# A change to a kernel

A Trainium2 kernel in raw Bass. Each change is traced through the code before it is run; then its result is given, and at the end why.

## The inputs

From the reference program:

~~~python
D_MODEL = 1024
BATCH = 1
SEQ = 256
DEPTH = 2
GRID_W = 64
CTX_LEN = 256
EPS = 1e-6
N_MOD = 6
HEAD_DIM = 64
N_Q_HEADS = 8
N_KV_HEADS = 2
Q_PER_KV = N_Q_HEADS // N_KV_HEADS
WINDOW = 128
ATTN_BLOCK = 128
BAND = 3 * ATTN_BLOCK
ROPE_BASE = 10000.0
FNET_GROUPS = 4
FNET_GROUP_DIM = 128
FNET_WIDTH = FNET_GROUPS * FNET_GROUP_DIM
HYENA_WIDTH = 512
HYENA_ORDER = 2
SHORT_CONV = 3
FILTER_EMB = 33
FILTER_BANDS = (FILTER_EMB - 1) // 2
FILTER_HIDDEN = 64
DECAY_TARGET = 1e-2
FAST_DECAY_PCT = 0.3
SLOW_DECAY_PCT = 1.5
ATTN_WIDTH = N_Q_HEADS * HEAD_DIM
KV_WIDTH = N_KV_HEADS * HEAD_DIM
N_BRANCHES = 3
Q_OFF = 0
K_OFF = Q_OFF + ATTN_WIDTH
V_OFF = K_OFF + KV_WIDTH
F_OFF = V_OFF + KV_WIDTH
H_OFF = F_OFF + FNET_WIDTH
G_OFF = H_OFF + (HYENA_ORDER + 1) * HYENA_WIDTH
IN_WIDTH = G_OFF + N_BRANCHES * D_MODEL
N_EXPERTS = 16
N_GROUPS = 4
EXPERTS_PER_GROUP = N_EXPERTS // N_GROUPS
TOP_K = 2
EXPERT_FF = 1024
EXPERT_BLOCK = 128
~~~

The reference program's inputs, by name, type and shape:

~~~text
x: float32 [1, 256, 1024]
c: float32 [1, 1024]
ctx: float32 [1, 256, 1024]
c_ctx: float32 [1024]
w_mod: float32 [2, 1024, 6144]
b_mod: float32 [2, 6144]
norm_mix: float32 [2, 1024]
norm_ffn: float32 [2, 1024]
w_in: float32 [2, 1024, 5888]
attn_sink: float32 [2, 8]
conv_w: float32 [2, 3, 1536]
conv_b: float32 [2, 1536]
filt_w1: float32 [2, 33, 64]
filt_b1: float32 [2, 64]
filt_freq: float32 [2, 64]
filt_w2: float32 [2, 64, 64]
filt_b2: float32 [2, 64]
filt_w3: float32 [2, 64, 2048]
hyena_bias: float32 [2, 2, 512]
w_branch_attn: float32 [2, 512, 1024]
w_branch_fnet: float32 [2, 512, 1024]
w_branch_hyena: float32 [2, 512, 1024]
w_out: float32 [2, 1024, 1024]
w_router: float32 [1024, 16]
b_router: float32 [16]
w_exp_gate: float32 [2, 16, 1024, 1024]
w_exp_up: float32 [2, 16, 1024, 1024]
w_exp_down: float32 [2, 16, 1024, 1024]
norm_final: float32 [1024]
~~~

## The kernel

This version passes the check below. Parts that the changes do not touch are left out, as marked.

~~~python
from contextlib import ExitStack
import concourse.bass as bass
from concourse import mybir
F32 = mybir.dt.float32
F32R = mybir.dt.float32r
I32 = mybir.dt.int32
ALU = mybir.AluOpType
ACT = mybir.ActivationFunctionType
AX = mybir.AxisListType
P = 128
D = 1024
KB = D // P
SEQ = 256
DEPTH = 2
# ... lines 15 to 20 left out
CH = 512
# ... lines 22 to 41 left out
C_EXP = C_MASK + 2 * 512
C_END = C_EXP + 64
# ... lines 44 to 49 stand in the diff
    return NH // NKV * g + (j ^ g)
def plan_jobs(l):
    T = tokens_of(l)
    S = list(range(len(T) // 2))
# ... lines 54 to 65 stand in the diff
        job("dve", "in", l, "kv", tb)
    for tb in T:
        job("act", "in", l, "f", tb)
    for tb in range(4):
        job("act", "kT", l, tb)
    for tb in T:
        job("act", "qT", l, tb)
    for s in S:
        for g in range(5):
            if g < 4:
                job("act", "fp", l, s, g)
# ... lines 77 to 95 left out
    for tb in T:
# ... lines 97 to 104 left out
    for tb in T:
        for half in range(2):
# ... lines 107 to 133 left out
def hybrid_kernel(nc, A, out):
# ... lines 135 to 144 left out
    DONE = {n: i + 1 for i, n in enumerate(order)}
    TAKEN, seen = {}, {"act": 0, "dve": 0}
    for n in order:
        seen[taker[n]] += 1
        TAKEN[n] = seen[taker[n]]
# ... lines 150 to 169 left out
        for key, _, _ in mix[n_mix:until]:
# ... lines 171 to 180 left out
    with ctx:
        def sb(name, shape, dt=F32):
            return ctx.enter_context(nc.sbuf_tensor(name, shape, dt))
        def sem(name):
            return ctx.enter_context(nc.semaphore(name))
# ... lines 186 to 191 left out
        hT = sb("hT", [P, KB, 512])
        work_at = -(-nc.sbuf_base // 32) * 32
        work = sb("work", [P, 8192])
        mixed_at = -(-nc.sbuf_base // 32) * 32
        mixed = sb("mixed", [P, 7168])
# ... lines 197 to 213 left out
        made_spectra = [spectra, mixed[:, 0:5120].rearrange("p (o b n) -> p o b n", o=2, b=5)]
# ... lines 215 to 221 left out
        w3 = [mixed[:, at:at + 1024].rearrange("p (o n) -> p o n", o=2) for at in (0, 6144)]
        decay = [t.rearrange("p (i n) -> p i n", i=2) for t in (mixed[:, 1024:2048], work[:, 6144:7168])]
# ... lines 224 to 230 stand in the diff
        B_bc = work[:, 2048:4096].rearrange("p (s n) -> p s n", s=2)
        G_bc = work[:, 4096:6144].rearrange("p (s n) -> p s n", s=2)
        hrow = work[:, 6144:8192].rearrange("p (i n) -> p i n", i=2)
        h2row = [hrow[:, 0, :], hrow[:, 1, :], mixed[:, 4096:5120], mixed[:, 5120:6144]]
        four = work[:, 0:1280]
        P_buf = work[:, 0:3120].rearrange("p (i g n) -> p i g n", i=3, g=2)
        PT = work[:, 3120:5168].rearrange("p (i g k n) -> p i g k n", i=2, g=2, k=4)
        inv_sum = work[:, 5632:6144].rearrange("p (i g n) -> p i g n", i=2, g=2)
        stage = work[:, 0:3072].rearrange("p (i j n) -> p i j n", i=2, j=3)
        Yspec = work[:, 0:4096].rearrange("p (s b n) -> p s b n", s=2, b=4)
        hy_tmp = work[:, 4096:5120].rearrange("p (i n) -> p i n", i=2)
        rope_tmp = work[:, 4096:5120].rearrange("p (i n) -> p i n", i=2)
        krow = work[:, 5120:5632].rearrange("p (t n) -> p t n", t=4)
        conv_w = [mixed[:, at:at + 2048].rearrange("p (j n) -> p j n", j=4) for at in (5120, 3072)]
        qrow = work[:, 6144:8192].rearrange("p (t n) -> p t n", t=4)
        got_a = lent(0, 4096).rearrange("p (i n) -> p i n", i=4)
        got_b = lent(4096, 4096).rearrange("p (i n) -> p i n", i=4)
# ... lines 248 to 257 left out
        hexp = mixed[:, 5120:6144].rearrange("p (i n) -> p i n", i=2)
# ... lines 259 to 299 left out
        w_tok = sb("w_tok", [P, 2, 4])
# ... lines 301 to 308 left out
        x_dram = nc.dram_tensor("x_dram", (P * 2, D), F32, kind="Internal").ap()
# ... lines 310 to 327 left out
        mm_done = sem("mm_done")
        act_took = sem("act_took")
        dve_took = sem("dve_took")
        dve_step = sem("dve_step")
# ... lines 332 to 335 left out
        ab_loaded = sem("ab_loaded")
        g_loaded = sem("g_loaded")
        squared = sem("squared")
        scaled = sem("scaled")
        var_ready = sem("var_ready")
        root_ready = sem("root_ready")
        rows_ready = sem("rows_ready")
        filt_loaded = [sem(f"filt_loaded{i}") for i in range(DEPTH)]
        taps_loaded = [sem(f"taps_loaded{i}") for i in range(DEPTH)]
        four_loaded = sem("four_loaded")
        bias_loaded = sem("bias_loaded")
        sin_in = sem("sin_in")
# ... lines 348 to 354 stand in the diff
        hT_high = sem("hT_high")
        mT_high = sem("mT_high")
# ... lines 357 to 393 left out
        got_loaded = [sem(f"got_loaded{i}") for i in range(4)]
        got_ready = sem("got_ready")
        combined = sem("combined")
# ... lines 397 to 399 left out
        over = [{n: sem(f"over{l}_{n}") for n in ("w", "idx", "xs", "xt", "xe", "gu", "s", "h", "ht", "he", "d", "ys",
                                                  "st", "got", "pace")} for l in range(DEPTH)]
        ctx.enter_context(nc.allow_non_contiguous_dma(reason="small vectors laid along the partitions"))
# ... lines 403 to 409 stand in the diff
            at = 2048 if g else 4608
            return mixed[:, at:at + CH], mixed[:, at + CH:at + 2 * CH]
# ... lines 412 to 463 left out
        def _(sp):
            owner = [None] * N_RAW
            def wait_place(i):
                if owner[i] is not None:
                    sp.wait_ge(owner[i][0], owner[i][1])
            def conv_weights(l, c):
                if c == 2:
                    sp.wait_ge(conv_done, 3 * T_BEFORE[l] + len(tokens_of(l)))
                w, loaded = conv_w[c % 2], convw_loaded[c % 2]
                sp.dma_start(w[:, 0:3, :], A["conv_w"][l, :, c * HY:(c + 1) * HY].partition_broadcast(P)).then_inc(loaded, 16)
                sp.dma_start(w[:, 3, :], A["conv_b"][l, c * HY:(c + 1) * HY].partition_broadcast(P)).then_inc(loaded, 16)
            def conv_rows(l, c, s):
                i = 3 * T_BEFORE[l] + c * len(tokens_of(l)) + 2 * s
                for b in range(2):
                    sp.wait_ge(hp_stored[b], 16 * (i // 2 + 1))
                for tt in range(2):
                    if i >= 2:
                        sp.wait_ge(conv_done, i - 1)
                    for j in range(3):
                        r = tt * P + j
                        sp.dma_start(stage[:, i % 2, j, :], hp_dram[2 * l + s, r:r + P, c * HY:(c + 1) * HY])\
                            .then_inc(stage_loaded[i % 2], 16)
                    i += 1
            for dst, src in filter_weights(0):
                sp.dma_start(dst, src).then_inc(filt_loaded[0], 16)
            for u in range(KB):
                dst, loaded, _ = unit_at(u)
                sp.dma_start(dst, unit_src(u)).then_inc(loaded, 16)
                if u == 1:
                    for to, w in tap_weights(0):
                        sp.dma_start(to, w).then_inc(taps_loaded[0], 16)
                if u == 3:
                    sp.dma_start(const[:, :], A["k_const"]).then_inc(const_loaded, 16)
            owner[3] = (unit_used, 1)
            n = 0
            for l in range(DEPTH):
                until = layer_start[l + 1] if l + 1 < DEPTH else len(mix)
                while n < until:
                    key, src, last = mix[n]
# ... lines 503 to 508 left out
                    for half in range(2):
                        wait_place(2 * s + half)
                        part = slice(half * k2, (half + 1) * k2)
                        sp.dma_start(dst[:, part, :], src[:, part, :]).then_inc(slot_loaded[2 * s + half], 16)
# ... lines 513 to 516 left out
                    if key[0] == "in":
                        seqs = range(len(tokens_of(l)) // 2)
                        if key[2] == "x1":
                            sp.wait_ge(mm_done, DONE[("hT", l, 0, 0, 0)])
                            if l == 0:
                                sp.wait_ge(mod_stored, 64)
                                sp.wait_ge(zero_stored, 64)
                            conv_weights(l, 0)
                            for o in range(2):
                                sp.wait_ge(spec_stored[o], 16 * (l + 1))
# ... lines 527 to 535 left out
                def load(e, p):
                    i = position(e, p) % N_RAW
                    if isinstance(e, int) and e == 0 and p < N_RAW:
                        wait_place(i)
                        if i // 2 == 2:
                            sp.wait_ge(mm_done, DONE[("o", l, 1, tokens_of(l)[-1])])
                    else:
                        sp.wait_ge(lo_done, ready_at(e, p) + (l * PER_LAYER - N_RAW))
# ... lines 544 to 559 left out
                with sp.If(busiest > P):
# ... lines 561 to 573 left out
                    sp.wait_ge(o["d"], NE * OVER_BLOCKS[l])
            sp.wait_ge(final_ready, 1)
            sp.dma_start(out[0, 0:P, :], final_rows[:, 0, :]).then_inc(out_stored, 16)
            sp.wait_ge(final_ready, 2)
            sp.dma_start(out[0, P:2 * P, :], final_rows[:, 1, :]).then_inc(out_stored, 16)
            sp.wait_ge(out_stored, 32)
        @block.gpsimd
        def _(pool):
            def rows_of(l, j):
                return mod_dram[l, :, j, :].partition_broadcast(P)
# ... lines 584 to 627 left out
            pool.dma_start(B_bc, rows_of(0, 0)).then_inc(ab_loaded, 16)
            pool.dma_start(A_bc, rows_of(0, 1)).then_inc(ab_loaded, 16)
            def store_spectra(l):
                for o in range(2):
                    pool.wait_ge(dve_took, TAKEN[("fk", l, o, 4)])
                    pool.dma_start(spec_dram[l, :, o * 5 * HY:(o + 1) * 5 * HY],
                                   made_spectra[l][:, o, :, :].rearrange("p b n -> p (b n)")).then_inc(spec_stored[o], 16)
            store_spectra(0)
# ... lines 636 to 644 stand in the diff
                    pool.wait_ge(spec_stored[o], 16 * (l + 1))
                pool.dma_start(spectra.rearrange("p o b n -> p (o b n)"), spec_dram[l]).then_inc(spec_loaded, 16)
                u0, u1 = UNITS_BEFORE[l + 1], UNITS_BEFORE[l + 2]
                pool.wait_ge(mm_done, DONE[("qT", l, T[-1])])
                load_unit(l, u0)
                pool.wait_ge(mm_done, DONE[("fy", l, len(T) // 2 - 1, 3)])
                pool.dma_start(hy_bias, A["hyena_bias"][l].partition_broadcast(P)).then_inc(bias_loaded, 16)
                pool.wait_ge(mm_done, DONE[("pv", l, T[-1], NH // NKV - 1)])
                bias_rows(u0 // KB)
                pool.wait_ge(y_ready, 2 * (T_BEFORE[l] + len(T)))
                pool.wait_ge(mm_done, DONE[("c", l, 1, len(T) // 2 - 1, 1)])
                if l:
                    pool.dma_start(G_bc, rows_of(l, 2)).then_inc(g_loaded, 16)
                for u in range(u0 + 1, u1):
# ... lines 659 to 661 left out
                    if u > u0 + KB and u % KB == 3:
                        pool.wait_ge(mod_stored, 64 * (u // KB))
                        bias_rows(u // KB)
                        if l == 0 and u // KB == 2:
                            pool.dma_start(G_bc, rows_of(l, 2)).then_inc(g_loaded, 16)
                pool.wait_ge(mm_done, DONE[("g", l, 2, 1, T[-1])])
# ... lines 668 to 674 left out
                pool.dma_start(B_bc, rows_of(l, 3)).then_inc(ab_loaded, 16)
                pool.dma_start(A_bc, rows_of(l, 4)).then_inc(ab_loaded, 16)
                for k, tb in enumerate(T):
                    if k == len(T) - 1:
                        pool.wait_ge(dve_took, TAKEN[("o", l, 1, T[-1])])
                        pool.dma_start(G_bc, rows_of(l, 5)).then_inc(g_loaded, 16)
                    pool.wait_ge(rows_ready, ROWS_AT[l, 1] + k + 1)
                    pool.dma_start(h2_of[l][tb * P:(tb + 1) * P, :], h2row[k]).then_inc(h2_stored[k % 2], 16)
# ... lines 683 to 687 left out
                pool.wait_ge(scattered, 16 * 2 * (T_BEFORE[l] + len(T)))
# ... lines 689 to 693 left out
                for b in range(2):
                    pool.wait_ge(h2_stored[b], 16 * (T_BEFORE[l] + len(T)) // 2)
                if l + 1 < DEPTH:
                    pool.wait_ge(dve_took, TAKEN[("tot", l)])
# ... lines 698 to 716 left out
                pool.wait_ge(dve_took, TAKEN[("tot", l)])
# ... lines 718 to 737 left out
                for k, tb in enumerate(T):
                    for i2, got in ((0, got_a), (1, got_b)):
                        pool.indirect_dma_start(got[:, k, :], None, ys_dram[:, :],
                                                bass.IndirectOffsetOnAxis(ap=idx_tok[:, i2, tb:tb + 1], axis=0),
                                                bounds_check=P * NE - 1, oob_is_err=False).then_inc(got_loaded[k], 16)
                with pool.If(busiest > P):
                    for k, tb in enumerate(T):
                        pool.wait_ge(got_loaded[k], 32 * (l + 1))
                        for i2, got in ((0, got_a), (1, got_b)):
                            pool.indirect_dma_start(got[:, k, :], None, ys_over[l][:, :],
                                                    bass.IndirectOffsetOnAxis(ap=idx_beyond[:, i2, tb:tb + 1], axis=0),
                                                    bounds_check=P * m_over - 1, oob_is_err=False).then_inc(o["got"], 16)
                    pool.wait_ge(o["got"], 32 * len(T))
# ... lines 751 to 761 stand in the diff
        def _(act):
            took = [0]
            def take(name):
                assert taker[name] == "act" and TAKEN[name] == took[0] + 1, name
                took[0] += 1
                act.wait_ge(mm_done, DONE[name])
                return bank[(DONE[name] - 1) % N_BANK]
# ... lines 769 to 773 left out
            act.wait_ge(c_loaded, 32)
            nc.scalar.activation(c_act[:, :, :], c_raw[:, :, :].rearrange("p s k -> p k s"), ACT.Silu).then_inc(c_ready, 1)
# ... lines 776 to 788 stand in the diff
                nc.scalar.activation(stat[:, 2, at:at + nt], stat[:, 1, at:at + nt], ACT.Sqrt).then_inc(root_ready, 1)
            def split_high(key):
                c = SPLIT_NO[key]
                s, v = slot_at[key]
                for q in range(4):
# ... lines 794 to 796 left out
                    elif key[0] == "o" and key[2] == 1:
                        T = tokens_of(key[1])
                        act.wait_ge(dve_took, TAKEN[("b", key[1], 2, 1, T[min(q, len(T) - 1)])])
                    else:
                        if q < 3:
                            act.wait_ge(split_used, 3 * (c - 1) + q + 1)
                        else:
                            act.wait_ge(mm_done, DONE[SPLIT[c - 1][1]])
                    cols, n = quarter(key, q)
                    nc.scalar.activation(high_of(key, q)[:, 0:n], ring[:, cols], ACT.Copy).then_inc(split_hi, 1)
                    yield
            def high_parts(l, tb, half, name, out_sem):
                act.wait_ge(mm_done, DONE[name])
# ... lines 810 to 821 left out
            def filter_step(l, g):
# ... lines 823 to 826 left out
                if g in (2, 4):
                    o = g // 4
                    for tt in range(2):
                        act.wait_ge(dve_took, TAKEN[("f3", l, o, 1, tt)])
                        if o:
                            act.wait_ge(mm_done, DONE[("fn", l, 0)])
                        nc.scalar.activation(filt_abs[l][:, tt, :], filt_pm[l][:, 1, tt, :], ACT.Abs).then_inc(diff_abs, 1)
            for kind, *what in OPENING:
                if kind == "filter":
# ... lines 836 to 854 stand in the diff
                for c, name in enumerate(("v", "x1", "x2")):
                    ahead = split_high(("in", l, ("x1", "x2", "q")[c]))
                    begin, end = (len(T) - 1, len(T)) if c == 0 else (0, len(T) // 2)
                    for k, tb in enumerate(T):
                        if k == begin:
                            for _ in range(3):
                                next(ahead)
                        if k == end:
                            next(ahead)
# ... lines 864 to 869 left out
                        act.dma_start(hp_dram[2 * l + tb // 2, r:r + P, c * HY:(c + 1) * HY], hstage[:, i % 2, :])\
                            .then_inc(hp_stored[i % 2], 16)
# ... lines 872 to 877 stand in the diff
                ahead = split_high(("g", l, 0, 0))
                for _ in range(3):
                    next(ahead)
                act.wait_ge(conv_done, 3 * T_BEFORE[l] + 2 * len(T))
                for k, tb in enumerate(T):
                    if k == len(T) // 2:
                        next(ahead)
# ... lines 885 to 923 left out
                for br in range(3):
                    for n in range(2):
# ... lines 926 to 928 left out
                        if br and n == 0:
                            act.wait_ge(dve_took, TAKEN[("b", l, br - 1, 1, T[-1])])
# ... lines 931 to 934 left out
                        if n == 0:
                            w = len(T) * P
                            if br:
                                act.wait_ge(mm_done, DONE[("b", l, br - 1, 1, T[-1])])
                            else:
                                act.wait_ge(act_took, TAKEN[("yhT", l, T[-1])])
                                act.wait_ge(dve_took, TAKEN[("pv", l, T[-1], NH // NKV - 1)])
# ... lines 942 to 948 left out
                for tb in T:
                    for half in range(2):
                        high_parts(l, tb, half, ("mT", l, tb, half), mT_high)
                    for _ in range(4 // len(T)):
# ... lines 953 to 959 stand in the diff
                    if k >= 2:
# ... lines 961 to 964 left out
                act.wait_ge(act_took, TAKEN[("r", l, T[-1])])
# ... lines 966 to 968 left out
                def high(e, p):
# ... lines 970 to 976 left out
                    if isinstance(e, int) and ready_at(e, p) <= N_SPLIT:
                        act.wait_ge(dve_took, TAKEN[("o", l, 1, T[-1])])
# ... lines 979 to 1061 left out
        def _(dve):
            steps = [0]
            took = [0]
            def link(ins):
                steps[0] += 1
                ins.then_inc(dve_step, 1)
                dve.wait_ge(dve_step, steps[0])
# ... lines 1069 to 1073 left out
            def TT(o, a, b, op):
                return nc.vector.tensor_tensor(o, a, b, op)
# ... lines 1076 to 1088 left out
            def hidden_layer(l, n):
# ... lines 1090 to 1094 left out
                nc.vector.tensor_scalar(h0, b[rows, 0:SEQ], fcol[rows, l, 2 * n:2 * n + 1], fcol[rows, l, 1:2],
                                        ALU.add, ALU.mult).then_inc(dve_took, 1)
# ... lines 1097 to 1107 left out
            def taps(l, o):
                if o:
                    dve.wait_ge(mm_done, DONE[("fk", l, 0, 4)])
                else:
                    dve.wait_ge(taps_loaded[l], 48)
                for sign in (1, 0):
                    for tt in range(2):
                        b = take(("f3", l, o, sign, tt))
                        TT(filt_pm[l][:, sign, tt, :], b[:, :], decay[l][:, tt, :], ALU.mult).then_inc(dve_took, 1)
                        dve.wait_ge(dve_took, took[0])
                for tt in range(2):
                    dve.wait_ge(diff_abs, 4 * l + 2 * o + tt + 1)
# ... lines 1120 to 1122 left out
                    TT(most_of, filt_pm[l][:, 0, tt, :], most_of, ALU.max).then_inc(abs_ready, 1)
            def tap_norm(l, o):
                b = take(("fn", l, o))
                nc.vector.reciprocal(rnorm[l], b[:, :]).then_inc(dve_took, 1)
                dve.wait_ge(dve_took, took[0])
            def tap_spectra(l, o):
                for k in range(5):
                    b = take(("fk", l, o, k))
                    TT(made_spectra[l][:, o, k, :], b[:, :], rnorm[l], ALU.mult).then_inc(dve_took, 1)
# ... lines 1132 to 1144 left out
            def inverse_rms(ph, at, nt, n=0):
                cols = slice(at, at + nt)
                s0, s1, s2, s3, s4 = (stat[:, i, cols] for i in range(5))
                dve.wait_ge(squared, SQUARES[ph] + at + nt)
                nc.vector.tensor_scalar(s1, s0, 1.0 / D, EPS, ALU.mult, ALU.add).then_inc(var_ready, 1)
                dve.wait_ge(root_ready, ROOTS[ph] + n + 1)
                link(nc.vector.reciprocal(s3, s2))
                link(TT(s4, s3, s3, ALU.mult))
                link(TT(s4, s4, s1, ALU.mult))
                link(nc.vector.tensor_scalar(s4, s4, -0.5, 1.5, ALU.mult, ALU.add))
                link(TT(s3, s3, s4, ALU.mult))
            def split_low(key):
                for q in range(4):
                    dve.wait_ge(split_hi, 4 * SPLIT_NO[key] + q + 1)
                    cols, n = quarter(key, q)
                    TT(m_lo[:, cols], ring[:, cols], high_of(key, q)[:, 0:n].bitcast(F32), ALU.subtract).then_inc(split_lo, 1)
                    yield
            link(nc.vector.memset(side[0:64, :], 1.0))
# ... lines 1163 to 1168 stand in the diff
            dve.wait_ge(small_loaded, N_SMALL)
            def low_parts(l, tb, half, name, lo, in_sem, v):
                b = take(name)
                dve.wait_ge(in_sem, v)
                TT(lo[:, tb, 4 * half:4 * half + 4, :], b[:, :].rearrange("p (k n) -> p k n", k=4),
# ... lines 1174 to 1201 stand in the diff
                sin = rope[:, tb, 2 * j + 1, :].rearrange("p (a b i) -> p a b i", a=2, b=2)
                t0 = rope_tmp[:, 0, 0:w].rearrange("p (h d) -> p h d", h=nh)
# ... lines 1204 to 1217 left out
            for l in range(DEPTH):
                T = tokens_of(l)
                nt = len(T)
                def convolve(c):
                    i = 3 * T_BEFORE[l] + c * nt
                    dve.wait_ge(convw_loaded[c % 2], 32 * ((2 * l + c // 2 if c % 2 == 0 else l) + 1))
                    for tb in T:
# ... lines 1225 to 1228 left out
                        link(TT(zt, st[:, 0, :], st[:, 1, :], ALU.add))
                        link(TT(zt, zt, st[:, 2, :], ALU.add))
                        TT(zt, zt, conv_w[c % 2][:, 3, :], ALU.add).then_inc(conv_done, 1)
                        i += 1
# ... lines 1233 to 1251 stand in the diff
                        dve.wait_ge(mm_done, DONE[("hT", l, 0, 3, 1)])
                    if tb < 2:
# ... lines 1254 to 1260 left out
                for c, name in ((1, "q"), (2, "kv")):
                    conv = convolve(c)
                    low = split_low(("in", l, name))
# ... lines 1264 to 1269 left out
                low = split_low(("in", l, "f"))
# ... lines 1271 to 1289 left out
                dve.wait_ge(mm_done, DONE[("fy", l, nt // 2 - 1, 3)])
                link(nc.vector.tensor_scalar(minus_sink, sink[:, l, :], -1.0, None, ALU.mult))
                def heads_of(a, j):
                    step = head_of(1, j) - head_of(0, j)
                    return a[:, j:j + step + 1:step]
                def row_sums(i):
                    dve.wait_ge(exp_done, 2 * (pb + i + 1))
                    link(nc.vector.reciprocal(inv_row[:, i % 4, :], row_sum[:, i % 4, :]))
                    if i >= 2:
                        dve.wait_ge(mm_done, DONE[("pt", l, *pairs[i - 2], 1)])
                    TT(inv_sum[:, i % 2, :, :], ident.unsqueeze(1).broadcast_to([P, NKV, P]),
                       inv_row[:, i % 4, :].unsqueeze(2).broadcast_to([P, NKV, P]), ALU.mult).then_inc(sum_ready, 1)
                for i in range(len(pairs) + 3):
                    if i < len(pairs):
                        tb, j = pairs[i]
                        nk = 512 if tb < 2 else 256
                        if i >= 3:
                            dve.wait_ge(mm_done, DONE[("pt", l, *pairs[i - 3], 1)])
                        link(nc.vector.tensor_copy(P_buf[:, i % 3, :, nk], heads_of(sink[:, l, :], j)))
                        m = mask[:, tb, :] if tb < 2 else mask[:, 0, 256:512]
                        for g in range(NKV):
                            b = take(("sc", l, tb, j, g))
                            nc.vector.tensor_tensor_reduce(P_buf[:, i % 3, g, 0:nk], b[:, 0:nk], m, 1.0, -3.0e38,
                                                           ALU.add, ALU.max, top[:, i % 4, g:g + 1]).then_inc(dve_took, 1)
# ... lines 1314 to 1359 left out
                for br in range(3):
# ... lines 1361 to 1374 left out
                    low = split_low(("g", l, br + 1, 0) if br < 2 else ("o", l, 0))
                    for n in range(2):
# ... lines 1377 to 1381 left out
                        for tb in T:
# ... lines 1383 to 1387 left out
                            gb = gate_buf[:, tb, n * CH:(n + 1) * CH]
# ... lines 1389 to 1401 left out
                low = split_low(("o", l, 1))
# ... lines 1403 to 1499 left out
                def low(e, p):
# ... lines 1501 to 1515 left out
                def hidden(e):
# ... lines 1517 to 1520 left out
                    for n in range(2):
                        TT(hexp[:, n, :], bank[3 + 2 * n][:, :], silu[:, n, :], ALU.mult).then_inc(h_done, 1)
                def low_of(bk, hi, lo, half, par, made, out_sem, v):
# ... lines 1524 to 1561 left out
                dve.wait_ge(dve_took, TAKEN[("tot", l)])
                busiest = dve.value_load(most[0:1, 0:1], min_val=0, max_val=512)
                with dve.If(busiest > P):
                    dve.wait_ge(ys_stored[0], 8 * (Lb + NE))
                    with dve.Fori(0, OVER_BLOCKS[l] * NE) as k:
                        dve.wait_ge(o["s"], k + 1)
                        for n in range(2):
                            t = TT(hexp[:, n, :], bank[3 + 2 * n][:, :], silu[:, n, :], ALU.mult)
# ... lines 1570 to 1574 left out
                if l + 1 < DEPTH:
# ... lines 1576 to 1578 left out
                    for g in range(1, 6):
                        filter_step(l + 1, g)
# ... lines 1581 to 1594 stand in the diff
            dve.wait_ge(final_loaded, 16)
            for tb in range(2):
# ... lines 1597 to 1599 left out
        def _(pe):
            at = [0]
            def begin(*name):
                i = at[0]
                assert order[i] == name, (order[i], name)
                if i >= N_BANK:
                    old = order[i - N_BANK]
                    pe.wait_ge(act_took if taker[old] == "act" else dve_took, TAKEN[old])
# ... lines 1608 to 1634 left out
            def taps(l, o):
                pe.wait_ge(hid_ready, l + 1)
                pe.wait_ge(taps_loaded[l], 48)
                for sign in (1, 0):
                    for tt in range(2):
                        b = begin("f3", l, o, sign, tt)
                        mm(b[:, :], hid[:, 3 - sign, tt * P:(tt + 1) * P], w3[l][:, o, :], True, True).then_inc(mm_done, 1)
# ... lines 1642 to 1679 left out
            for l in range(DEPTH):
# ... lines 1681 to 1683 left out
                def turn_row(p, k, tb, row):
                    pe.wait_ge(rows_ready, ROWS_AT[l, p] + k + 1)
                    for half in range(2):
                        b = begin("hT", l, p, tb, half)
                        turn(b, row[:, half * 512:(half + 1) * 512], 4).then_inc(mm_done, 1)
                def part_products(b, lo, tb, key, q, last):
                    hi = high_of(key, q)
                    cols, n = quarter(key, q)
                    c = n // 2
                    for k in range(2):
                        kk = 2 * q + k
                        th, tl = hT_hi[:, kk, tb * P:(tb + 1) * P], lo[:, tb, kk, :]
                        wh = hi[:, k * c:(k + 1) * c]
                        wl = m_lo[:, cols.start + k * c:cols.start + (k + 1) * c]
                        mm(b[:, 0:c], th, wh, kk == 0, False)
                        mm(b[:, 0:c], th, wl, False, False)
                        ins = mm(b[:, 0:c], tl, wh, False, kk == KB - 1)
                    if q == 3:
                        ins.then_inc(mm_done, 1)
                    elif last:
                        ins.then_inc(split_used, 1)
                def project(key, names, tbs, lo=hT_lo, ready=None):
                    n0 = 4 * SPLIT_NO[key]
                    if ready is None:
                        banks = [begin(*n) for n in names]
                        for q in range(4):
                            pe.wait_ge(split_lo, n0 + q + 1)
                            for b, tb in zip(banks, tbs):
                                part_products(b, lo, tb, key, q, tb == tbs[-1])
                            if key[0] == "g":
                                ride(l, key[2], "g", 4 * key[3] + q)
                        return
                    for name, tb in zip(names, tbs):
                        pe.wait_ge(dve_took, TAKEN[ready(tb)])
# ... lines 1718 to 1732 stand in the diff
                    turn(b, krow[:, tb, :], 1).then_inc(mm_done, 1)
                for tb in T:
                    pe.wait_ge(dve_took, TAKEN[("in", l, "q", tb)])
# ... lines 1736 to 1738 left out
                pe.wait_ge(act_took, TAKEN[("in", l, "f", T[-1])])
                for s in range(nt // 2):
                    for g in range(5):
# ... lines 1742 to 1747 left out
                        if g > 0:
                            pe.wait_ge(act_took, TAKEN[("fp", l, s, g - 1)])
# ... lines 1750 to 1756 left out
                pe.wait_ge(act_took, TAKEN[("qT", l, T[-1])])
                for i in range(len(pairs) + 3):
# ... lines 1759 to 1775 left out
                    if i >= 3:
                        tb, j = pairs[i - 3]
                        kb = range(4) if tb < 2 else range(2, 4)
                        pe.wait_ge(act_took, TAKEN[("pt", l, tb, j, 1)])
# ... lines 1780 to 1787 left out
                pe.wait_ge(conv_done, 3 * (T_BEFORE[l] + nt))
                for o in range(2):
                    for s in range(nt // 2):
                        if o:
                            pe.wait_ge(y_ready, 2 * T_BEFORE[l] + 2 * (s + 1))
# ... lines 1793 to 1966 left out
def _constants():
# ... lines 1968 to 1996 left out
    for half, pos in ((0, t // 64), (1, t % 64)):
# ... lines 1998 to 2015 left out
    tt = pos / f32(255)
# ... lines 2017 to 2046 left out
~~~

## The check

Each version is built for the chip and then run in the instruction-level simulator with its race detector on. The run must end, and the outputs must be finite and agree with the reference within bounds. A version can fail by a data race, a semaphore race, a deadlock, NaN or inf, wrong values, a read of memory that it has not written, or a refusal by the build. The simulator fills memory that was never written with NaN and refuses most reads of bytes that still belong to an earlier tile. The race detector takes semaphore waits and drains, with what follows from them, as order. Queue order serves between TensorE's matmuls and transposes, except in the row-tile case below; on another engine it does not order a compute instruction's write after an earlier compute instruction's read, whatever the distance. It also counts as data races, when nothing orders them, two engines on one PSUM bank and 32-partition quadrant, reads included; two matmuls from different row tiles of one tiling mode into one bank and quadrant; and two Pool instructions in which different Q7 cores both read or both write the same 16 partitions, the cores being counted from each operand's start partition. A wait on an engine's compute instruction covers its earlier compute instructions. Most reads of SBUF or PSUM bytes last written under another tensor's name are refused, padding included.

## Change 1, to the kernel above

~~~diff
--- before.py
+++ after.py
@@ -44,6 +44,16 @@
 FR0, FR1, FI0, FI1, FIZ, FRN = range(6)
 def tokens_of(l):
     return [0, 1, 2, 3] if l < DEPTH - 1 else [0, 1]
+def late_rows(l):
+    return [tb for tb in range(4) if tb not in tokens_of(l)]
+def first_chunk(l):
+    T = tokens_of(l)
+    out = [("row", 0), ("row", 1)]
+    for tb in T:
+        out.append(("v", tb))
+        if tb + 2 in T:
+            out.append(("row", tb + 2))
+    return out
 def head_pairs(l):
     return [(tb, j) for tb in tokens_of(l) for j in range(NH // NKV)]
 def head_of(g, j):
@@ -54,12 +64,18 @@
     out = []
     def job(who, *name):
         out.append((name, who))
-    for tb in range(4):
-        for half in range(2):
-            job("dve", "hT", l, 0, tb, half)
-    for c in ("v", "x1", "x2"):
+    for step in first_chunk(l):
+        if step[0] == "row":
+            for half in range(2):
+                job("dve", "hT", l, 0, step[1], half)
+        else:
+            job("act", "in", l, "v", step[1])
+    for c in ("x1", "x2"):
         for tb in T:
             job("act", "in", l, c, tb)
+        for tb in late_rows(l) if c == "x1" else ():
+            for half in range(2):
+                job("dve", "hT", l, 0, tb, half)
     for tb in T:
         job("dve", "in", l, "q", tb)
     for tb in range(4):
@@ -224,7 +240,7 @@
         feats = [mixed[0:33, 2304:2560], work[0:33, 7168:7424]]
         w1 = [mixed[0:33, 2048:2112], work[0:33, 7424:7488]]
         w2 = [mixed[0:64, 2112:2240], work[0:64, 7488:7616]]
-        rnorm = [mixed[:, 2560:3072], work[:, 0:512]]
+        rnorm = [mixed[:, 2560:3072], mixed[:, 5120:5632]]
         zero_i = mixed[:, 2240:2240 + ROWS_PER_PART].bitcast(I32)
         zeros = mixed[0:4, 5632:5632 + 3 * HY]
         A_bc = work[:, 0:2048].rearrange("p (s n) -> p s n", s=2)
@@ -348,7 +364,7 @@
         spec_stored = [sem(f"spec_stored{i}") for i in range(2)]
         spec_loaded = sem("spec_loaded")
         x_loaded = sem("x_loaded")
-        x_stored = sem("x_stored")
+        x_stored = [sem(f"x_stored{i}") for i in range(2)]
         split_hi = sem("split_hi")
         split_lo = sem("split_lo")
         split_used = sem("split_used")
@@ -403,7 +419,7 @@
         block = ctx.enter_context(nc.Block())
         T_BEFORE = [0, 4]
         SQUARES = [0, 4, 8, 12, 14]
-        ROOTS = [0, 1, 5, 6, 8]
+        ROOTS = [0, 1, 5, 7, 9]
         ROWS_AT = {(0, 0): 0, (0, 1): 4, (1, 0): 8, (1, 1): 12}
         N_SMALL = 16 * 4
         def group_stage(g):
@@ -636,9 +652,6 @@
             for l in range(DEPTH):
                 T = tokens_of(l)
                 Lb = NE * l
-                if l > 0:
-                    pool.dma_start(B_bc, rows_of(l, 0)).then_inc(ab_loaded, 16)
-                    pool.dma_start(A_bc, rows_of(l, 1)).then_inc(ab_loaded, 16)
                 pool.wait_ge(conv_done, 3 * (T_BEFORE[l] + len(T)))
                 pool.dma_start(four, A["k_four"]).then_inc(four_loaded, 16)
                 for o in range(2):
@@ -751,11 +764,14 @@
                 nc.gpsimd.tensor_tensor(pace, pace, pace, ALU.subtract).then_inc(got_ready, 1)
                 pool.wait_ge(got_ready, l + 1)
                 if l + 1 < DEPTH:
+                    pool.dma_start(B_bc, rows_of(l + 1, 0)).then_inc(ab_loaded, 16)
+                    pool.dma_start(A_bc, rows_of(l + 1, 1)).then_inc(ab_loaded, 16)
                     for tb in range(2):
                         pool.wait_ge(combined, tb + 1)
-                        pool.dma_start(x_dram[tb * P:(tb + 1) * P, :], x[:, tb, :]).then_inc(x_stored, 16)
+                        pool.dma_start(x_dram[tb * P:(tb + 1) * P, :], x[:, tb, :]).then_inc(x_stored[tb], 16)
                     store_spectra(l + 1)
-                    pool.wait_ge(x_stored, 32)
+                    for tb in range(2):
+                        pool.wait_ge(x_stored[tb], 16)
             pool.dma_start(final_w, A["norm_final"].partition_broadcast(P)).then_inc(final_loaded, 16)
             pool.wait_ge(final_loaded, 16)
         @block.scalar
@@ -776,13 +792,12 @@
             def squares(ph, tbs, ready):
                 for k, tb in enumerate(tbs):
                     ready(k)
-                    dump = [hexp.rearrange("p i n -> p (i n)")] if ph == 2 else [hrow[:, i, :] for i in range(2)]
+                    dump = [hrow[:, i, :] for i in range(2)]
                     if k >= len(dump):
                         act.wait_ge(squared, SQUARES[ph] + k + 1 - len(dump))
                     nc.scalar.activation(dump[k % len(dump)], x[:, tb, :], ACT.Square,
                                          accum_out=stat[:, 0, k:k + 1]).then_inc(squared, 1)
-            def square_of(ph, k, tb):
-                out = h2row[k]
+            def square_of(ph, k, tb, out):
                 nc.scalar.activation(out, x[:, tb, :], ACT.Square, accum_out=stat[:, 0, k:k + 1]).then_inc(squared, 1)
             def root(ph, at, nt, n=0):
                 act.wait_ge(var_ready, ROOTS[ph] + n + 1)
@@ -836,19 +851,24 @@
                     filter_step(*what)
                     if what == [0, 4]:
                         squares(0, range(4), lambda k: act.wait_ge(x_loaded, 32))
+                        root(0, 0, 4)
                     if what == [0, 6]:
                         for _ in split_high(("in", 0, "v")):
                             pass
-            root(0, 0, 4)
             for l in range(DEPTH):
                 T = tokens_of(l)
                 Lb = NE * l
                 if l:
-                    squares(2 * l, range(4), lambda k: act.wait_ge(combined, T_BEFORE[l - 1] + k + 1))
-                    root(2 * l, 0, 4)
-                for tb in range(4):
+                    squares(2 * l, range(2), lambda k: act.wait_ge(combined, T_BEFORE[l - 1] + k + 1))
+                    root(2 * l, 0, 2)
+                def rows_high(tb):
                     for half in range(2):
                         high_parts(l, tb, half, ("hT", l, 0, tb, half), hT_high)
+                for tb in T:
+                    rows_high(tb)
+                for tb in late_rows(l):
+                    act.wait_ge(combined, T_BEFORE[l - 1] + tb + 1)
+                    square_of(2 * l, tb, tb, got_a[:, tb, :])
                 i = 3 * T_BEFORE[l]
                 if l == 0:
                     act.wait_ge(spec_stored[0], 16)
@@ -872,6 +892,11 @@
                         i += 1
                     for _ in ahead:
                         pass
+                    if c == 0 and late_rows(l):
+                        root(2 * l, 2, 2, 1)
+                    if c == 1:
+                        for tb in late_rows(l):
+                            rows_high(tb)
                 for name in ("kv", "f"):
                     for _ in split_high(("in", l, name)):
                         pass
@@ -953,7 +978,7 @@
                         next(ahead)
                 for k, tb in enumerate(T):
                     act.wait_ge(dve_took, TAKEN[("o", l, 1, tb)])
-                    square_of(2 * l + 1, k, tb)
+                    square_of(2 * l + 1, k, tb, h2row[k])
                     root(2 * l + 1, k, 1, k)
                     if k:
                         transposed(l, T[k - 1])
@@ -1163,6 +1188,8 @@
             link(nc.vector.memset(side[64:P, :], -1.0))
             for kind, *what in OPENING:
                 if kind == "filter":
+                    if what == [0, 5]:
+                        inverse_rms(0, 0, 4)
                     filter_step(*what)
                 elif kind == "group":
                     modulation(*what)
@@ -1174,28 +1201,43 @@
                    hT_hi[:, 4 * half:4 * half + 4, tb * P:(tb + 1) * P].bitcast(F32), ALU.subtract).then_inc(dve_took, 1)
             def low_rows(l, tb):
                 if l and tb < 2:
-                    dve.wait_ge(x_stored, 16 * (tb + 1))
+                    dve.wait_ge(x_stored[tb], 16)
                 for half in range(2):
                     low_parts(l, tb, half, ("hT", l, 0, tb, half), hT_lo, hT_high, 8 * l + 2 * tb + half + 1)
             def modulated(row, k, tb):
                 link(nc.vector.scalar_tensor_tensor(out=row, in0=x[:, tb, :], scalar=stat[:, 3, k:k + 1],
                                                     in1=A_bc[:, tb // 2, :], op0=ALU.mult, op1=ALU.mult))
                 TT(row, row, B_bc[:, tb // 2, :], ALU.add).then_inc(rows_ready, 1)
-            def norm(l):
+            def first_norm(l):
                 ph = 2 * l
-                inverse_rms(ph, 0, 4)
+                if l:
+                    inverse_rms(ph, 0, 2)
                 dve.wait_ge(ab_loaded, 32 * (ph + 1))
-                for tb in range(4):
+                T = tokens_of(l)
+                for tb in T:
                     if tb >= 2:
                         dve.wait_ge(mm_done, DONE[("hT", l, 0, tb - 2, 1)])
                     modulated(hrow[:, tb % 2, :], tb, tb)
                     if l == 0 and tb == 1:
                         for _ in split_low(("in", 0, "v")):
                             pass
-                    if tb >= 2:
-                        low_rows(l, tb - 2)
-                low_rows(l, 2)
-                low_rows(l, 3)
+                    if tb:
+                        low_rows(l, tb - 1)
+                low_rows(l, T[-1])
+            def late_norm(l):
+                inverse_rms(2 * l, 2, 2, 1)
+                for tb in late_rows(l):
+                    dve.wait_ge(mm_done, DONE[("hT", l, 0, tb - 2, 1)])
+                    modulated(hrow[:, tb % 2, :], tb, tb)
+            def combine(l, k, tb):
+                dve.wait_ge(got_loaded[k], 32 * (l + 1))
+                dve.wait_ge(scaled, T_BEFORE[l] + k + 1)
+                ga, gb = got_a[:, k, :], got_b[:, k, :]
+                link(nc.vector.scalar_tensor_tensor(out=gb, in0=gb, scalar=w_tok[:, 1, k:k + 1], in1=ga,
+                                                    op0=ALU.mult, op1=ALU.add))
+                link(TT(gb, gb, G_bc[:, tb // 2, :], ALU.mult))
+                TT(x[:, tb, :], x[:, tb, :], gb, ALU.add).then_inc(combined, 1)
+                dve.wait_ge(combined, T_BEFORE[l] + k + 1)
             def rotate(src, tb, nh, j, dst):
                 w = nh * HD
                 cos = rope[:, tb, 2 * j, :].unsqueeze(1).broadcast_to([P, nh, HD])
@@ -1233,19 +1275,27 @@
                         dve.wait_ge(conv_done, i)
                         yield
                 Lb = NE * l
-                norm(l)
+                first_norm(l)
+                for tb in late_rows(l):
+                    combine(l - 1, tb, tb)
                 conv = convolve(0)
                 low = split_low(("in", l, "x1"))
                 for _ in range(3):
                     next(low)
+                if late_rows(l):
+                    next(low)
+                    late_norm(l)
                 next(conv)
-                next(low)
+                if not late_rows(l):
+                    next(low)
                 next(conv)
                 low = split_low(("in", l, "x2"))
                 for _ in conv:
                     next(low)
                 for _ in low:
                     pass
+                for tb in late_rows(l):
+                    low_rows(l, tb)
                 def query(k, tb):
                     b = take(("in", l, "q", tb))
                     if k == 0:
@@ -1581,14 +1631,8 @@
                 dve.wait_ge(g_loaded, 16 * (2 * l + 2))
                 dve.wait_ge(got_ready, l + 1)
                 for k, tb in enumerate(T):
-                    dve.wait_ge(got_loaded[k], 32 * (l + 1))
-                    dve.wait_ge(scaled, T_BEFORE[l] + k + 1)
-                    ga, gb = got_a[:, k, :], got_b[:, k, :]
-                    link(nc.vector.scalar_tensor_tensor(out=gb, in0=gb, scalar=w_tok[:, 1, k:k + 1], in1=ga,
-                                                        op0=ALU.mult, op1=ALU.add))
-                    link(TT(gb, gb, G_bc[:, tb // 2, :], ALU.mult))
-                    TT(x[:, tb, :], x[:, tb, :], gb, ALU.add).then_inc(combined, 1)
-                    dve.wait_ge(combined, T_BEFORE[l] + k + 1)
+                    if l + 1 == DEPTH or tb not in late_rows(l + 1):
+                        combine(l, k, tb)
                 if l + 1 < DEPTH:
                     filter_step(l + 1, 6)
             inverse_rms(4, 0, 2)
@@ -1718,15 +1762,20 @@
                         b = begin(*name)
                         for q in range(4):
                             pe.wait_ge(split_lo, n0 + q + 1)
-                            part_products(b, lo, tb, key, q, tb == tbs[-1])
-                for tb in range(4):
-                    turn_row(0, tb, tb, hrow[:, tb % 2, :])
-                for c in ("v", "x1", "x2", "q", "kv", "f"):
+                            part_products(b, lo, tb, key, q, tb == T[-1])
+                for kind, tb in first_chunk(l):
+                    if kind == "row":
+                        turn_row(0, tb, tb, hrow[:, tb % 2, :])
+                    else:
+                        project(("in", l, "v"), [("in", l, "v", tb)], [tb], ready=lambda tb: ("hT", l, 0, tb, 1))
+                for c in ("x1", "x2", "q", "kv", "f"):
                     tbs = range(4) if c == "kv" else T
+                    if c == "kv":
+                        pe.wait_ge(dve_took, TAKEN[("hT", l, 0, 3, 1)])
+                    project(("in", l, c), [("in", l, c, tb) for tb in tbs], tbs)
                     if c == "x1":
-                        pe.wait_ge(dve_took, TAKEN[("hT", l, 0, 3, 1)])
-                    project(("in", l, c), [("in", l, c, tb) for tb in tbs], tbs,
-                            ready=(lambda tb: ("hT", l, 0, tb, 1)) if c == "v" else None)
+                        for tb in late_rows(l):
+                            turn_row(0, tb, tb, hrow[:, tb % 2, :])
                 for tb in range(4):
                     pe.wait_ge(dve_took, TAKEN[("in", l, "kv", tb)])
                     b = begin("kT", l, tb)
~~~

### Trace

1. The hunks in order.
- Planner: `late_rows` and `first_chunk`. Layer 0 gives row0, row1, v0, row2, v1, row3, v2, v3, and late rows []. Layer 1 gives row0, row1, v0, v1, and late rows [2, 3], which are planned after x1.
- `rnorm[1]` goes from `work[0:512]` to `mixed[5120:5632]`.
- `x_stored` becomes two semaphores; `ROOTS` becomes [0,1,5,7,9].
- Pool: the layer-1 loads of `B_bc`/`A_bc` move ahead of the x stores.
- ACT: the phase 2 dump goes to `hrow`; `square_of` takes an output; `root(0,0,4)` moves into the opening; late squares go to `got_a`; a second root follows v, and late `rows_high` follows x1.
- DVE: `first_norm`, `late_norm` and `combine`; the late combines move into layer 1.
- PE: v is projected between rows; late rows are turned after x1.

2. Planner and PSUM banks. Layer 0 begins hT0 ×2, hT1 ×2, v0, hT2 ×2, v1 as jobs 0..7 of the layer, then hT3, then v2 and v3. If there are eight banks, the reuse waits name jobs that DVE takes early. ACT takes v0 only after all four `rows_high`; hT3 does not need v0's bank, so nothing circular appears. PE's printed order follows `first_chunk`, then x1, then the late rows, as the plan lists them.

3. Counts. Roots: phase 0 has 1, phase 1 has 4, phase 2 has 2, phase 3 has 2, which gives bases 0,1,5,7,9. Squares: phase 2 starts at 8; the two early ones reach 10, and the late wait is 8+2+2 = 12, matching two more. `hT_high` for layer 1, row 2, half 0 waits 8+4+0+1 = 13; ACT makes rows 0 and 1 (9..12) first, so the order matches. `ab_loaded` for phase 2 waits 96 = 6×16. The numbers agree.

4. `x_stored`. Is one DMA's arrival able to meet another's wait? Each semaphore now carries a single DMA of 16 and DVE waits 16 on `x_stored[tb]`. This closes.

5. `rnorm[1]` over `hexp`, both at mixed 5120. DVE writes `hexp` for the experts, and later writes `rnorm[1]` after `take(("fn", l, o))`, whose `mm_done` covers earlier PE reads. The old ACT dump into `hexp` is gone. `conv_w[0]` also covers 5120:7168; SP waits `DONE[("hT", l, 0, 0, 0)]`, which follows `rows_ready`, which follows DVE's `filter_step(l + 1, 6)`. Closed as far as printed; lines 215 to 221 are left out.

6. ACT's dump into `hrow` (work 6144:8192) over `decay[1]`, `feats[1]`, `w1[1]`, `w2[1]`. ACT waits `combined` ≥ 1, which DVE raises after filter steps 1..5; the taps and hidden layers come before step 6. The instruction order on DVE and the wait cover those readers. DVE then overwrites `hrow` after `squared`. No conflict here.

7. `got_a` as a dump. `square_of(2 * l, tb, tb, got_a[:, tb, :])` follows `act.wait_ge(combined, T_BEFORE[l - 1] + tb + 1)`, i.e. 3 and 4, and `combine` reads `ga` before that increment. `stat[:, 0, 2:4]` is written by ACT and read by DVE after squared 12. Ordered.

8. Is the late chain circular? DVE: `first_norm`, combines 2 and 3, four quarters of x1's low, then `late_norm`, which needs ACT's second root. ACT reaches that root after v and after finishing x1's high quarters; the last of those needs v on PE, which needs only rows 0 and 1. DVE has already made the lows. No cycle.

9. `A_bc` and `B_bc` now live longer in layer 1. `late_norm` runs `modulated(hrow[:, tb % 2, :], tb, tb)` with tb = 2, 3, so it reads `A_bc[:, 1, :]` = work 1024:2048 and `B_bc[:, 1, :]` = work 3072:4096. Who else writes there? `stage = work[:, 0:3072]`: slot 0 is work 0:1536, slot 1 is work 1536:3072. Both overlap work 1024:2048.

10. When does SP fill `stage` for layer 1, chunk v? In `conv_rows(1, 0, 0)`, i = 12. It waits `hp_stored[b]` ≥ 16·(6+1) = 112 for both b, then `conv_done` ≥ 11 and 12, which layer 0 has already met. Then it loads `stage[:, 0, j, :]` and, for i = 13, `stage[:, 1, j, :]`. The only layer-1 condition printed there is that v0 and v1 have been stored.

11. Does storing v imply that `late_norm` is over? In layer 0 it does imply the norm is finished: ACT runs `rows_high` for all of T before taking v, so hT row 3, and thus DVE's last `modulated`, comes earlier. In layer 1, `for tb in T` covers rows 0 and 1 only. ACT then waits `combined` 3 and 4, squares, takes v0 and v1 and stores them. DVE's `late_norm` comes later still; it even waits for the root that ACT issues after the v loop (`if c == 0 and late_rows(l): root(2 * l, 2, 2, 1)`). So the v stores precede the late reads of `A_bc` in program flow.

12. Could another SP wait order the load? Before the change all four `turn_row` calls preceded v on PE, so `hp_stored` carried that order; now it does not. The wait on `DONE[("hT", l, 0, 0, 0)]` concerns row 0 only. A wait on x2's low parts before this load would be circular, because DVE's first `next(conv)` precedes `low` of x2. A wait on late hT rows or `rows_ready` would serve; none is printed, and lines 527 to 535, where `conv_rows` is called, are left out. The SP hunks are empty. The Trainium skill's overview says that engines are unsynchronised except by semaphores, so an SP DMA write and a DVE read of work 1024:2048 stand unordered.

13. Weighing. Semaphore counts, the bank plan and the moved `rnorm` hold. The serious fault is the stage load into `A_bc[:, 1, :]` while `late_norm` still needs it: the load may land first or meet the read. A race detector should report it before any values are compared. The remaining doubt is an unseen SP wait. The forecast is a data race in layer 1.

Verdict before the run: it fails with a data race (chance of passing: 24 in 100).

### Result

The version failed with a data race.

~~~text
RaceCondition: Single-core race (core 0)
READ(work) without proper synchronization with prior op WRITE(work) that updates stage_loaded0 to 336, but this READ only waited on stage_loaded0 >= 288. The prior op is SDMA packets on HWDGE queue of SP (qSPDynamicHW) engines 0,1,2,3,4,5,6,7,8,9,10,11,12,13,14,15 (#294 on engine 0).
Prior Instruction I-453 :  SP DMACopy out=[dt.float32@work_set+1024:[[8192, 128], [1, 512]]] in=[dt.float32@hp_dram_set+795648:[[1536, 128], [1, 512]]] queue=qSPDynamicHW mode=Copy oob_is_err=True cce_op=AluOpType.bypass single_packet=False ant_dge_precooked=True  update:S[stage_loaded0]+=16
Current Instruction I-5325 : DVE TensorScalarPtr wait:S[mm_done]>=288 out=[dt.float32@work_set+6144:[[8192, 128], [1, 1024]]] in=[dt.float32@x_set+2048:[[4096, 128], [1, 1024]], dt.float32@stat_set+14:[[20, 128], [1, 1]], dt.float32@work_set+1024:[[8192, 128], [1, 1024]]] op0=AluOpType.mult reverse0=False op1=AluOpType.mult reverse1=False apply_transpose=False is_tensor_scalar_addr=False is_scalar_tensor_tensor=True is_tensor_tensor_scan=False negate_second_output=False  update:S[dve_step]++1
~~~

## Trying a fix

Steps 9 to 12 found it. The SP copy to `work_set+1024` is `stage` slot 0, j = 2; `stage_loaded0` 336 is 288 from layer 0 plus three loads. I-5325 is `late_norm` reading `A_bc[:, 1, :]` for row 2. `conv_rows` must wait for all four rows.

~~~diff
--- before.py
+++ after.py
@@ -491,4 +491,6 @@
             def conv_rows(l, c, s):
                 i = 3 * T_BEFORE[l] + c * len(tokens_of(l)) + 2 * s
+                if c == 0:
+                    sp.wait_ge(rows_ready, ROWS_AT[l, 0] + 4)
                 for b in range(2):
                     sp.wait_ge(hp_stored[b], 16 * (i // 2 + 1))
~~~

In layer 1, `rows_ready` 12 follows `late_norm`'s last read of `A_bc`, so both `stage` slots load afterwards. In layer 0 the count is 4. `late_norm` comes before `next(conv)` and needs x1's weights, whose load is printed ahead of the `in` branch, so no cycle is seen. The risks are the left-out calls of `conv_rows` and a second fault, likely around the lent `got_a` and `got_b` or the late rows. Chance of passing: 77 in 100.

The patched version passed the check.

The run confirms that the wait closes the reported race and that no second fault shows; the patched version was not run on a chip. The patch cures the fault. It also holds back loads that need no such wait: those for j = 0 and 1 into slot 0 touch work 0:1024 only, outside `A_bc[:, 1, :]`, yet wait too. In layer 0 the count of 4 is already implied. That slot 1 raced as well is likely, not run.

## Why change 1 failed

The deciding rule is the one in the Trainium skill's overview: engines synchronize only through semaphores. Before the change, PE ran `turn_row` for all four rows before v, so stored v rows implied that `A_bc` was finished with. With `first_chunk` giving layer 1 only rows 0 and 1, that implication is lost. The hazard is real on a chip too: the scale may be overwritten before it is read.

The trace in hindsight. The forecast was right. Steps 9 to 11 decided it, and they hold. Step 12 left open an unseen SP wait in the left-out lines around the `conv_rows` calls; the result settles that none ordered this load. Steps 5 and 6 rest partly on the left-out DVE body of `filter_step`; the message does not settle them, though the patched version passed with those lines unchanged.

To carry over. When part of a stage's work is moved after the step whose completion releases a buffer to another engine, recheck every overlay of that buffer: the old completion wait may no longer cover the late reads.
